# A change to a kernel

A Trainium2 kernel in raw Bass. Each change is traced through the code before it is run; then its result is given, and at the end why.

## The inputs

From the reference program:

~~~python
D_MODEL = 2048
BATCH = 1
SEQ = 256
DEPTH = 1
N_MEM = 256
EPS = 1e-6
DA_HEADS = 8
DA_QK_DIM = 64
DA_V_DIM = 2 * DA_QK_DIM
DA_ROT_DIM = DA_QK_DIM // 4
ROPE_THETA = 500000.0
Q_BLOCK = 128
RET_HEADS = 8
RET_QK_DIM = 64
RET_V_DIM = 128
RET_ROT_BASE = 10000.0
RET_CHUNK = 128
MEM_HEADS = 4
MEM_HEAD_DIM = 256
D_FF = 256 * (-(-(8 * D_MODEL) // (3 * 256)))
DA_Q_W = DA_HEADS * 2 * DA_QK_DIM
DA_K_W = DA_HEADS * 2 * DA_QK_DIM
DA_V_W = DA_HEADS * DA_V_DIM
RET_Q_W = RET_HEADS * RET_QK_DIM
RET_K_W = RET_HEADS * RET_QK_DIM
RET_V_W = RET_HEADS * RET_V_DIM
RET_G_W = RET_HEADS * RET_V_DIM
MEM_W = MEM_HEADS * MEM_HEAD_DIM
N_BRANCH = 3
GATE_W = N_BRANCH * D_MODEL
IN_SIZES = (DA_Q_W, DA_K_W, DA_V_W, RET_Q_W, RET_K_W, RET_V_W, RET_G_W, MEM_W, GATE_W)
IN_COLS = DA_Q_W + DA_K_W + DA_V_W + RET_Q_W + RET_K_W + RET_V_W + RET_G_W + MEM_W + GATE_W
kernel_name = 'hybrid_diffattn_retention_memxattn_swiglu'
_drawn_inputs = setup_inputs
def setup_inputs(seed: int = 0) -> dict:
    key = jax.random.key(seed)
    ks = jax.random.split(key, 32)
    f32 = jnp.float32
    def w(k, shape, fan_in):
        return jax.random.normal(k, shape, f32) * (fan_in ** -0.5)
    def gain(k, shape):
        return 1.0 + 0.02 * jax.random.normal(k, shape, f32)
    L, D = DEPTH, D_MODEL
    return {
        'x': jax.random.normal(ks[0], (BATCH, SEQ, D), f32),
        'mem': jax.random.normal(ks[1], (BATCH, N_MEM, D), f32),
        'positions': jnp.broadcast_to(jnp.arange(SEQ, dtype=jnp.int32)[None, :], (BATCH, SEQ)),
        'attn_norm_g': gain(ks[2], (L, D)),
        'w_in': w(ks[3], (L, D, IN_COLS), D),
        'da_q_norm_g': gain(ks[4], (L, DA_QK_DIM)),
        'da_k_norm_g': gain(ks[5], (L, DA_QK_DIM)),
        'da_lambda_q1': 0.1 * jax.random.normal(ks[6], (L, DA_QK_DIM), f32),
        'da_lambda_k1': 0.1 * jax.random.normal(ks[7], (L, DA_QK_DIM), f32),
        'da_lambda_q2': 0.1 * jax.random.normal(ks[8], (L, DA_QK_DIM), f32),
        'da_lambda_k2': 0.1 * jax.random.normal(ks[9], (L, DA_QK_DIM), f32),
        'da_subln_g': gain(ks[10], (L, DA_V_DIM)),
        'ret_norm_g': gain(ks[11], (L, RET_V_DIM)),
        'mem_norm_g': gain(ks[12], (L, D)),
        'w_mem_kv': w(ks[13], (L, D, 2 * MEM_W), D),
        'mem_q_norm_g': gain(ks[14], (L, MEM_HEAD_DIM)),
        'mem_k_norm_g': gain(ks[15], (L, MEM_HEAD_DIM)),
        'w_o_da': w(ks[16], (L, DA_V_W, D), DA_V_W),
        'w_o_ret': w(ks[17], (L, RET_V_W, D), RET_V_W),
        'w_o_mem': w(ks[18], (L, MEM_W, D), MEM_W),
        'w_out': w(ks[19], (L, D, D), D),
        'ffn_norm_g': gain(ks[20], (L, D)),
        'w_ffn_gate': w(ks[21], (L, D, D_FF), D),
        'w_ffn_up': w(ks[22], (L, D, D_FF), D),
        'w_ffn_down': w(ks[23], (L, D_FF, D), D_FF),
    }
def setup_inputs(seed=0):
    import zlib
    import numpy as np
    out = dict(_drawn_inputs(seed))
    spreads = {}
    factors = {'attn_norm_g': 2.802,
     'da_q_norm_g': 7.353,
     'da_k_norm_g': 6.263,
     'da_lambda_q1': 5.128,
     'da_lambda_k2': 8.0,
     'da_subln_g': 5.853,
     'ret_norm_g': 8.0,
     'mem_norm_g': 8.0,
     'mem_q_norm_g': 8.0,
     'mem_k_norm_g': 8.0,
     'ffn_norm_g': 4.287}
    for name, (base, spread) in spreads.items():
        noise = np.random.default_rng([zlib.crc32(name.encode()), seed]).standard_normal(out[name].shape)
        drawn = base * np.exp(spread * noise) if base else spread * noise
        out[name] = __import__('jax').numpy.asarray(drawn.astype(out[name].dtype))
    for name, factor in factors.items():
        out[name] = (out[name] * factor).astype(out[name].dtype)
    return out
~~~

## The kernel

This version passes the check below. Parts that the changes do not touch are left out, as marked.

~~~python
from contextlib import ExitStack
import numpy as np
import concourse.bass as bass
from concourse import mybir
F32 = mybir.dt.float32
F32R = mybir.dt.float32r
I32 = mybir.dt.int32
ALU = mybir.AluOpType
ACT = mybir.ActivationFunctionType
AX = mybir.AxisListType
P = 128
D = 2048
TB = 2
TOK = TB * P
NCOL = 512
KD = D // P
# ... lines 17 to 22 left out
D_FF = 5632
NF = D_FF // NCOL
DA_Q0, DA_K0, DA_V0 = 0, 1024, 2048
RT_Q0, RT_K0, RT_V0, RT_G0 = 3072, 3584, 4096, 5120
MQ0, GATE0 = 6144, 7168
# ... lines 28 to 36 stand in the diff
TWO_PI = (6.28125, 0.0019350051879882812, 3.019916050173085e-07)
ROUND = 12582912.0
def shape_constants():
    da = np.float32(DA_THETA) ** (-np.arange(DA_ROT // 2, dtype=np.float32) * np.float32(2.0) / np.float32(DA_ROT))
# ... lines 41 to 43 left out
def program(nc, x, mem, positions, w_in, da_q_norm_g, da_k_norm_g, da_lambda_q1, da_lambda_k1,
# ... lines 45 to 48 left out
    NROT = DA_ROT // 2 + RT_D // 2
    R1 = DA_ROT // 2
    with ExitStack() as ctx:
        def sb(name, shape, dt=F32):
# ... lines 53 to 70 stand in the diff
        g_cols = sb("g_cols", [P, 3 * KD])
        g_da = sb("g_da", [P, 2, DA_D])
        g_mem = sb("g_mem", [P, 2, MEM_D])
# ... lines 74 to 90 left out
        row_rstd = sb("row_rstd", [P, 3, TB])
        mx = sb("mx", [P, 4, 2])
        nmx = sb("nmx", [P, 4, 2])
# ... lines 94 to 99 stand in the diff
        pT = qn_flat[:, 0:768].rearrange("p (j c) -> p j c", j=2)
        osb = pm_flat[:, 0:512].rearrange("p (a c) -> p a c", a=2)
        ret_prod = pm_flat[:, 0:512].rearrange("p (n c) -> p n c", n=4)
# ... lines 103 to 105 left out
        tanh_g = qn[:, :, :, P:2 * P]
# ... lines 107 to 112 left out
        gt = proj[:, :, MQ0:MQ0 + NCOL]
        sg = proj[:, :, MQ0 + NCOL:MQ0 + 2 * NCOL]
        acc = [ctx.enter_context(nc.psum_tensor(f"acc{i}", [P, TB, NCOL], F32)) for i in range(2)]
        at = ctx.enter_context(nc.psum_tensor("at", [P, 4, 512], F32))
        loaded = [sem(f"loaded{i}") for i in range(RING)]
        hi_done, lo_done = sem("hi_done"), sem("lo_done")
        pair_used = sem("pair_used")
        acc_free = [sem(f"acc_free{i}") for i in range(2)]
        mem_in, x_in = [sem(f"mem_in{i}") for i in range(TB)], [sem(f"x_in{i}") for i in range(TB)]
        memT_in = [sem(f"memT_in{i}") for i in range(len(MEM_PIECES))]
        xT_in = [sem(f"xT_in{i}") for i in range(4)]
        x_again = sem("x_again")
        const_in = sem("const_in")
        gains_in = sem("gains_in")
        zeroed, masks = sem("zeroed"), sem("masks")
        row_sq, row_sum, row_mean, row_root = sem("row_sq"), sem("row_sum"), sem("row_mean"), sem("row_root")
        row_half = sem("row_half")
        col_ps, col_hi, col_lo = sem("col_ps"), sem("col_hi"), sem("col_lo")
        setup_v, setup_a = sem("setup_v"), sem("setup_a")
        end_done, end_added = sem("end_done"), sem("end_added")
        out_done = sem("out_done")
        def phase_sems(tag, names):
            return {n: sem(f"{tag}_{n}") for n in names}
        M = phase_sems("mem", "squared summed mean root normed values turned copied scored maxed negmax exped recip "
                              "weighed pT_ps pT ov hi lo".split())
        A = phase_sems("da", "squared summed mean root scaled gained rprod rot turned copied scored masked maxed "
                             "negmax exped recip lrecip second mixed pT_ps pT ov osq osum omean oroot onorm oT_ps "
                             "hi lo".split())
        R = phase_sems("ret", "decays tanh rprod rot turned copied scored weighed ov osq osum omean oroot onorm gmul "
# ... lines 142 to 147 stand in the diff
        w_in2, w_kv2, w_out2 = w_in[0], w_mem_kv[0], w_out[0]
        w_g2, w_u2, w_d2 = w_ffn_gate[0], w_ffn_up[0], w_ffn_down[0]
        @block.sync
        def _(sp):
            def load(w, row0, col0, g, s):
                if not (isinstance(g, int) and g < RING):
                    sp.wait_ge(lo_done, g - RING + 1)
                sp.dma_start(raw[:, s % RING], tiles(w, row0, col0)).then_inc(loaded[s % RING], 16)
            def load_chunk(w, row0, col0, g, s, n=KD // 2):
                for k in range(n):
                    load(w, row0 + 2 * P * k, col0, g + k, s + k)
            def const(dst, src, done):
                sp.dma_start(dst, src).then_inc(done, 16)
            def transposed(dst, src, k0, k1, done):
                sp.dma_start(dst[:, k0 // 8, k0 % 8:(k1 - 1) % 8 + 1, :],
                             src[k0 * P:k1 * P, :].rearrange("(k p) c -> p k c", p=P)).then_inc(done, 16)
            def mem_piece(n):
                transposed(memT, mem_t, *MEM_PIECES[n], memT_in[n])
            def rows(c0, src, t, done):
                sp.dma_start(proj[:, t, c0:c0 + D], src[0, t * P:(t + 1) * P, :]).then_inc(done[t], 16)
# ... lines 168 to 170 left out
            for g in range(1, 32):
# ... lines 172 to 177 left out
                if g in (21, 23, 24, 26):
                    n = (21, 23, 24, 26).index(g)
                    sp.wait_ge(row_sq, 2)
# ... lines 181 to 193 left out
            for gate, wo, g0 in ((GATE_MEM, w_o_mem, G_MB), (GATE_DA, w_o_da, G_DB), (GATE_RT, w_o_ret, G_RB)):
                with sp.Fori(1, 5) as n:
                    load_chunk(w_in2, 0, n * NCOL + (gate - NCOL), n * 12 + (g0 - 12), 0)
                    load_chunk(wo[0], 0, n * NCOL - NCOL, n * 12 + (g0 - 4), 8, 4)
                if gate == GATE_DA:
                    sp.wait_ge(A["lo"], 4)
                    for t in range(TB):
                        sp.dma_start(proj[:, t, 0:D], x[0, t * P:(t + 1) * P, :]).then_inc(x_again, 16)
            with sp.Fori(0, 4) as n:
# ... lines 203 to 222 stand in the diff
        def _(pool):
            nc.gpsimd.memset(ident[:], 0.0).then_inc(zeroed, 1)
            nc.gpsimd.memset(mask[:], 0.0).then_inc(zeroed, 1)
# ... lines 226 to 245 left out
            with pool.Fori(0, MEM_H) as i:
                head_roots(M["mean"], M["root"], i, 4)
            with pool.Fori(0, 4) as i:
                head_roots(A["mean"], A["root"], i, 16)
                head_roots(A["omean"], A["oroot"], i, 4)
# ... lines 251 to 256 stand in the diff
                act.wait_ge(loaded[s % RING],
                            (g // RING + 2) * 16 if isinstance(g, int) else g * 4 + (32 - 4 * (s % RING)))
                act.wait_ge(pair_used, g + 1)
                act.activation(w_hi[:, s % RING], raw[:, s % RING], ACT.Copy).then_inc(hi_done, 1)
            def row_squares(k, t, ready, c0):
                act.wait_ge(ready, 16)
                if k == 0:
                    act.wait_ge(col_lo, KD)
                else:
                    act.wait_ge(row_sq, t + 1)
                act.activation(proj[:, t, 2 * D:3 * D], proj[:, t, c0:c0 + D], ACT.Square,
                               accum_out=row_ss[:, k, t:t + 1]).then_inc(row_sq, 1)
            def high_input(norm, ks, dst, src):
                for k in ks:
                    act.activation(dst[:, k, :], src[:, k // 8, k % 8, :], ACT.Copy,
                                   scale=g_cols[:, norm * KD + k:norm * KD + k + 1]).then_inc(col_hi, 1)
            def high_columns(n0, ks, dst, scale, shift=0):
                for k in ks:
                    act.wait_ge(col_ps, n0 + k + 1 - 2 * KD)
                    act.activation(dst[:, (k + shift) % KD, :], at[:, k % 4, 0:TOK], ACT.Copy,
                                   scale=scale(k)).then_inc(col_hi, 1)
            def evacuate(g, p, norm, dst):
                act.wait_ge(pair_used, g + 1)
                for t in range(TB):
                    e = act.activation(dst[:, t], acc[p][:, t, :], ACT.Copy, scale=row_rstd[:, norm, t:t + 1])
                e.then_inc(acc_free[p], 1)
            act.wait_ge(zeroed, 4)
            act.activation(nmx[:, 0, 0:1], minus_half[:, 0:1], ACT.Copy)
            for s in range(RING):
                act.wait_ge(loaded[s], 16)
                act.activation(w_hi[:, s], raw[:, s], ACT.Copy).then_inc(hi_done, 1)
# ... lines 288 to 315 left out
            for s in range(16):
# ... lines 317 to 320 left out
                if s in (7, 15):
                    c0 = MQ0 + (s // 8) * NCOL
# ... lines 323 to 410 left out
            with act.Fori(0, 4) as i:
                for s in range(12):
                    if s == 0:
                        for j in range(2):
                            e = act.activation(dec[:, j, 0:256], rel[:], ACT.Exp,
                                               scale=sc[:, ds(i * 2 + (NROT + j), 1)])
                        e.then_inc(R["decays"], 1)
                        act.activation(tanh_g, proj[:, :, ds(i * 256 + RT_G0, 256)].rearrange(
                                           "p t (j d) -> p t j d", j=2), ACT.Tanh,
                                       scale=0.5).then_inc(R["tanh"], 1)
# ... lines 421 to 428 left out
                    if s == 10:
                        act.wait_ge(R["oT_ps"], i + 1)
                        act.activation(oT_hi[:, ds(i * 2, 2), :], at[:, 0, :].rearrange("p (a b) -> p a b", a=2),
                                       ACT.Copy).then_inc(R["hi"], 1)
# ... lines 433 to 443 left out
            def residual_squares(n):
                act.wait_ge(acc_free[n % 2], U_OUT + n // 2 + 2)
                act.wait_ge(row_sq, 4 + 2 * n)
                for t in range(TB):
                    act.activation(kvm[:, t, 0:NCOL], proj[:, t, n * NCOL:(n + 1) * NCOL], ACT.Square,
                                   accum_out=x2_ss[:, t, n:n + 1]).then_inc(row_sq, 1)
            def residual_columns(n):
                high_columns(3 * KD, range(4 * n, 4 * n + 4), hT_hi, lambda k: g_cols[:, 2 * KD + k:2 * KD + k + 1])
            for s in range(32):
                if s == 2:
                    high_columns(2 * KD, range(12, KD), oT_hi, lambda k: 0.5, 8)
                if s >= 8 and s % 8 == 1:
                    residual_squares(s // 8 - 1)
                if s >= 8 and s % 8 == 2:
# ... lines 458 to 496 stand in the diff
                ins.then_inc(s, 1)
                v.wait_ge(s, value)
            def low(g, s):
                v.wait_ge(hi_done, g + (RING + 1))
                v.tensor_tensor(w_lo[:, s % RING], raw[:, s % RING], w_hi[:, s % RING].bitcast(F32),
                                ALU.subtract).then_inc(lo_done, 1)
            def row_means(k):
                for t in range(TB):
                    v.wait_ge(row_sq, 2 * k + t + 1)
                    v.tensor_scalar(row_ms[:, k, t:t + 1], row_ss[:, k, t:t + 1], 1.0 / D, EPS, ALU.mult,
                                    ALU.add).then_inc(row_mean, 1)
            def low_columns(n0, ks, dst, hi, scale, shift=0):
                for k in ks:
                    v.wait_ge(col_hi, n0 + k + 1)
                    v.scalar_tensor_tensor(out=dst[:, (k + shift) % KD, :], in0=at[:, k % 4, 0:TOK], scalar=scale(k),
                                           in1=hi[:, (k + shift) % KD, :].bitcast(F32), op0=ALU.mult,
                                           op1=ALU.subtract).then_inc(col_lo, 1)
            def low_input(norm, ks, dst, hi, src):
                for k in ks:
                    v.wait_ge(col_hi, norm * KD + k + 1)
                    v.scalar_tensor_tensor(out=dst[:, k, :], in0=src[:, k // 8, k % 8, :],
                                           scalar=g_cols[:, norm * KD + k:norm * KD + k + 1],
                                           in1=hi[:, k, :].bitcast(F32), op0=ALU.mult,
                                           op1=ALU.subtract).then_inc(col_lo, 1)
            def mean_squares(src, n, width, i, X, summed, mean):
                step(v.tensor_reduce(ss[:, 0:n], src, AX.X, ALU.add), X[summed], i + 1)
                v.tensor_scalar(ms[:, 0:n], ss[:, 0:n], 1.0 / width, EPS, ALU.mult, ALU.add).then_inc(X[mean], 1)
            for p in range(2):
                v.nop().then_inc(acc_free[p], 1)
            for s in range(RING):
                v.wait_ge(hi_done, s + 1)
                v.tensor_tensor(w_lo[:, s], raw[:, s], w_hi[:, s].bitcast(F32), ALU.subtract).then_inc(lo_done, 1)
# ... lines 529 to 639 left out
            def gated(i, s, g0, u0, first, n0):
                if s == 11:
                    v.wait_ge(pair_used, i * 12 + (g0 + 12))
                    v.wait_ge(acc_free[0], i + (u0 + 2))
                    dst = kvm[:, :, ds(i * NCOL, NCOL)]
# ... lines 645 to 705 left out
            with v.Fori(0, 4) as i:
                for s in range(12):
                    if s == 0:
                        H = RT_D // 2
                        for t in range(TB):
# ... lines 711 to 716 left out
                            dst = qn[:, t, :, 0:128].rearrange("p k (j d) -> p k j d", j=2)
# ... lines 718 to 733 left out
                    if s == 7:
# ... lines 735 to 752 left out
                        v.tensor_tensor(o4, o4, tanh_g, ALU.mult).then_inc(R["gated"], 1)
                    if s == 10:
                        v.wait_ge(R["hi"], i + 1)
                        v.tensor_tensor(oT_lo[:, ds(i * 2, 2), :], at[:, 0, :].rearrange("p (a b) -> p a b", a=2),
                                        oT_hi[:, ds(i * 2, 2), :].bitcast(F32), ALU.subtract).then_inc(R["lo"], 1)
# ... lines 758 to 769 left out
            def residual(g, p, dst):
                v.wait_ge(pair_used, g + 1)
                v.tensor_tensor(dst, acc[p][:], dst, ALU.add).then_inc(acc_free[p], 1)
            v.wait_ge(x_again, 32)
            def residual_columns(n):
                low_columns(3 * KD, range(4 * n, 4 * n + 4), hT_lo, hT_hi,
                            lambda k: g_cols[:, 2 * KD + k:2 * KD + k + 1])
            for s in range(32):
                if s == 2:
                    low_columns(2 * KD, range(12, KD), oT_lo, oT_hi, lambda k: 0.5, 8)
                if s >= 8 and s % 8 == 2:
                    residual_columns(s // 8 - 1)
                if s % 8 == 7:
# ... lines 783 to 801 stand in the diff
                if s == 3:
                    v.wait_ge(row_sq, 4 + 8)
# ... lines 804 to 840 stand in the diff
                tok = slice(t * P, (t + 1) * P)
                for n, (a, w) in enumerate(((hi, w_hi), (hi, w_lo), (lo, w_hi))):
                    e = pe.matmul(acc[p][:, t, :], a[:, k0 + k, tok], w[:, s % RING, k, :],
                                  start=first and k == 0 and n == 0, stop=last and k == 1 and n == 2)
                return e
            def pair(g, s, hi, lo, k0, p, first, last, col=None):
                pe.wait_ge(lo_done, g + 1)
                if col is not None:
                    pe.wait_ge(col_lo, col)
# ... lines 850 to 853 left out
            def chunk_pair(g, s, hi, lo, k0, kk, nk, u, p, col=None):
                if kk == 0:
                    pe.wait_ge(acc_free[p], u + 1)
                e = pair(g, s, hi, lo, k0 + 2 * kk, p, kk == 0, kk == nk - 1, col)
                e.then_inc(pair_used, 1)
            def turn(out, src):
                return pe.transpose(out, src, ident[:])
            def turn_columns(n0, ks, src, c0):
                for k in ks:
                    pe.wait_ge(col_lo, n0 + k - 3)
# ... lines 864 to 998 left out
            for s in range(12):
# ... lines 1000 to 1002 left out
                if 1 <= s <= 4:
                    turn_columns(2 * KD, range(2 * s - 2, 2 * s), kvm, 0)
            turn_columns(2 * KD, range(8, 12), kvm, 0)
            for s in range(32):
                chunk_pair(G_OUT + s, s, oT_hi, oT_lo, 8 - 16 * (s % 8 > 3), s % 8, 8, U_OUT + s // 16, (s // 8) % 2,
                           2 * KD + 2 * s + 2 if s < 8 else None)
                if s == 1:
                    pe.wait_ge(merged, 8)
                    turn_columns(2 * KD, range(12, KD), kvm, 0)
                if s >= 8 and s % 8 == 0:
# ... lines 1013 to 1055 stand in the diff
        'mem_k_norm_g', 'w_o_da', 'w_o_ret', 'w_o_mem', 'w_out', 'w_ffn_gate', 'w_ffn_up', 'w_ffn_down']
def kernel(**inputs):
    import concourse.bacc as _bacc
# ... lines 1059 to 1075 left out
~~~

## The check

Each version is built for the chip and then run in the instruction-level simulator with its race detector on. The run must end, and the outputs must be finite and agree with the reference within bounds. A version can fail by a data race, a semaphore race, a deadlock, NaN or inf, wrong values, a read of memory that it has not written, or a refusal by the build. The simulator fills memory that was never written with NaN and refuses most reads of bytes that still belong to an earlier tile. The race detector takes semaphore waits and drains, with what follows from them, as order. Queue order serves between TensorE's matmuls and transposes, except in the row-tile case below; on another engine it does not order a compute instruction's write after an earlier compute instruction's read, whatever the distance. It also counts as data races, when nothing orders them, two engines on one PSUM bank and 32-partition quadrant, reads included; two matmuls from different row tiles of one tiling mode into one bank and quadrant; and two Pool instructions in which different Q7 cores both read or both write the same 16 partitions, the cores being counted from each operand's start partition. A wait on an engine's compute instruction covers its earlier compute instructions. Most reads of SBUF or PSUM bytes last written under another tensor's name are refused, padding included.

## Change 1, to the kernel above

~~~diff
--- before.py
+++ after.py
@@ -28,9 +28,14 @@
 GATE_DA, GATE_RT, GATE_MEM = GATE0, GATE0 + D, GATE0 + 2 * D
 RING = 4
 G_KV, G_MQ, G_PROJ, G_MB, G_DB, G_RB, G_OUT, G_F0, G_F = 0, 32, 48, 144, 192, 240, 288, 320, 336
-G_END = G_F + 24 * (NF - 1)
 U_KV, U_MQ, U_PROJ, U_MB, U_DB, U_RB, U_OUT, U_F0, U_F = 0, 2, 3, 9, 13, 17, 21, 23, 24
-U_END = U_F + 3 * (NF - 1)
+S, N = True, False
+GU = (N, S, N, S, S, N, S, N)
+KPAIR = (4, 0, 5, 1, 2, 6, 3, 7)
+UNIT_PART = (0, 1, 3, 4, 6, 8, 9, 11, 12, 13, 14, 15)
+PARTS, UNITS, SLOTS, RAWS, NS = 16, 12, 4, 3, 4
+ALIGN = 8
+N0, S0W, S0T, N1, S1W, S1T, S2W, S2T, N2, S3W, S3T, N3, D0, D1, D2, D3 = range(PARTS)
 MEM_PIECES = ((0, 2), (2, 4), (4, 8), (8, 12), (12, 16))
 NEG = -1.0e30
 FAR = 3.0e7
@@ -53,18 +58,6 @@
             return ctx.enter_context(nc.sbuf_tensor(name, shape, dt))
         def sem(name):
             return ctx.enter_context(nc.semaphore(name))
-        raw = sb("raw", [P, RING, 2, NCOL])
-        w_hi = sb("w_hi", [P, RING, 2, NCOL], F32R)
-        w_lo = sb("w_lo", [P, RING, 2, NCOL], F32R)
-        hT_hi = sb("hT_hi", [P, KD, TOK], F32R)
-        hT_lo = sb("hT_lo", [P, KD, TOK], F32R)
-        oT_hi = sb("oT_hi", [P, KD, TOK], F32R)
-        oT_lo = sb("oT_lo", [P, KD, TOK], F32R)
-        proj = sb("proj", [P, TB, GATE0])
-        kvm = sb("kvm", [P, TB, D])
-        sq = sb("sq", [P, TB, 2, 256])
-        qn = sb("qn", [P, TB, 2, 256])
-        pm = sb("pm", [P, 4, 384])
         ident = sb("ident", [P, P])
         mask = sb("mask", [P, P])
         rel = sb("rel", [P, 256])
@@ -94,6 +87,46 @@
         den = sb("den", [P, 4, 2])
         rden = sb("rden", [P, 4, 2])
         lrden = sb("lrden", [P, 2, 2])
+        sb("align", [P, ALIGN])
+        hT_hi = sb("hT_hi", [P, KD, TOK], F32R)
+        hT_lo = sb("hT_lo", [P, KD, TOK], F32R)
+        with ExitStack() as mixers:
+            def mixer(name, shape, dt=F32):
+                return mixers.enter_context(nc.sbuf_tensor(name, shape, dt))
+            raw = mixer("raw", [P, RING, 2, NCOL])
+            w_hi = mixer("w_hi", [P, RING, 2, NCOL], F32R)
+            w_lo = mixer("w_lo", [P, RING, 2, NCOL], F32R)
+            oT_hi = mixer("oT_hi", [P, KD, TOK], F32R)
+            oT_lo = mixer("oT_lo", [P, KD, TOK], F32R)
+            kvm = mixer("kvm", [P, TB, D])
+            proj = mixer("proj", [P, TB, GATE0])
+            sq = mixer("sq", [P, TB, 2, 256])
+            qn = mixer("qn", [P, TB, 2, 256])
+            pm = mixer("pm", [P, 4, 384])
+        def block4(name, dt=F32):
+            return sb(name, [P, 4, NCOL], dt)
+        aT_hi = sb("aT_hi", [P, 4, TOK], F32R)
+        aT_lo = sb("aT_lo", [P, 4, TOK], F32R)
+        down = [sb(f"down{n}", [P, TB, NCOL]) for n in range(2)]
+        f_hi2, f_hi3 = block4("f_hi2", F32R), block4("f_hi3", F32R)
+        f_lo2, f_lo3 = block4("f_lo2", F32R), block4("f_lo3", F32R)
+        f_hi0, f_hi1 = block4("f_hi0", F32R), block4("f_hi1", F32R)
+        f_lo0, f_lo1 = block4("f_lo0", F32R), block4("f_lo1", F32R)
+        f_raw0, f_raw1 = block4("f_raw0"), block4("f_raw1")
+        sb("rows_t0", [P, D])
+        f_raw2 = block4("f_raw2")
+        sum0 = block4("sum0")
+        sb("act_t0", [P, 2 * NCOL])
+        sb("rows_t1", [P, D])
+        sum1 = block4("sum1")
+        cmb_hi = sb("cmb_hi", [P, NS, 4, P], F32R)
+        sb("act_t1", [P, 2 * NCOL])
+        cmb_lo = sb("cmb_lo", [P, NS, 4, P], F32R)
+        u2 = sb("u2", [P, NCOL])
+        f_hi = (f_hi0, f_hi1, f_hi2, f_hi3)
+        f_lo = (f_lo0, f_lo1, f_lo2, f_lo3)
+        f_raw = (f_raw0, f_raw1, f_raw2)
+        sums = (sum0, sum1)
         sq_flat, qn_flat, pm_flat = (a[:].rearrange(r) for a, r in (
             (sq, "p t k d -> p (t k d)"), (qn, "p t k d -> p (t k d)"), (pm, "p b c -> p (b c)")))
         qkT = sq_flat.rearrange("p (j c) -> p j c", j=2)
@@ -142,6 +175,14 @@
                               "gated oT_ps hi lo".split())
         merged = sem("merged")
         ff_ps, ff_hi, ff_lo = sem("ff_ps"), sem("ff_hi"), sem("ff_lo")
+        f_loaded = [sem(f"f_loaded{n}") for n in range(RAWS)]
+        part_hi, part_lo, part_done = sem("part_hi"), sem("part_lo"), sem("part_done")
+        sum_a, sum_b, sum_done = sem("sum_a"), sem("sum_b"), sem("sum_done")
+        cmb_f, cmb_split = sem("cmb_f"), sem("cmb_split")
+        p1_out, u2_made, u3_made, u_done = sem("p1_out"), sem("u2_made"), sem("u3_made"), sem("u_done")
+        gate_sum, up_sum, silu_done, gated_up = sem("gate_sum"), sem("up_sum"), sem("silu_done"), sem("gated_up")
+        up_scaled = sem("up_scaled")
+        down_out, down_added = sem("down_out"), [sem(f"down_added{n}") for n in range(2)]
         block = ctx.enter_context(nc.Block())
         def tiles(w, row0, col0):
             return w[ds(row0, 2 * P), ds(col0, NCOL)].rearrange("(k p) n -> p k n", p=P)
@@ -203,20 +244,38 @@
                 load_chunk(w_out2, 0, n * NCOL, n * 8 + G_OUT, 0)
             load_chunk(w_g2, 0, 0, G_F0, 0)
             load_chunk(w_u2, 0, 0, G_F0 + 8, 8)
-            with sp.Fori(1, NF) as f:
-                g0 = f * 24 + (G_F - 24)
-                load_chunk(w_g2, 0, f * NCOL, g0, 0)
-                load_chunk(w_u2, 0, f * NCOL, g0 + 8, 8)
-                for n in range(4):
-                    load_chunk(w_d2, f * NCOL - NCOL, n * NCOL, g0 + (16 + 2 * n), 2 * n, 2)
+            sp.wait_ge(row_sq, 4 + 8)
+            def quad(f, u, first):
+                r, col = u % RAWS, f * NCOL
+                top = [f * NCOL + (k * P - NCOL) for k in (0, 2)]
+                if not (first and u < RAWS):
+                    sp.wait_ge(part_lo, f * PARTS + (UNIT_PART[u - RAWS] + 1 - PARTS - (PARTS if u < RAWS else 0)))
+                if u < 8:
+                    q = KPAIR[u]
+                    sp.dma_start(f_raw[r][:, 1:3], tiles(w_g2, 2 * P * q, col)).then_inc(f_loaded[r], 16)
+                    sp.dma_start(f_raw[r][:, 0:4:3], tiles(w_u2, 2 * P * q, col)).then_inc(f_loaded[r], 16)
+                else:
+                    for k in range(2):
+                        sp.dma_start(f_raw[r][:, 2 * k:2 * k + 2], tiles(w_d2, top[k], (u - 8) * NCOL)
+                                     ).then_inc(f_loaded[r], 16)
+            for u in range(UNITS):
+                quad(1, u, True)
+            with sp.Fori(2, NF) as f:
+                sp.compute_val(f * (4 * NCOL))
+                for u in range(UNITS):
+                    quad(f, u, False)
             for n in range(4):
-                load_chunk(w_d2, (NF - 1) * NCOL, n * NCOL, G_END + 2 * n, 2 * n, 2)
+                r = n % RAWS
+                sp.wait_ge(part_lo, (NF - 1) * PARTS + (UNIT_PART[UNITS - RAWS + n] + 1 - PARTS if n < RAWS else 1))
+                for k in range(0, 4, 2):
+                    sp.dma_start(f_raw[r][:, k:k + 2], tiles(w_d2, (NF - 1) * NCOL + k * P, n * NCOL)
+                                 ).then_inc(f_loaded[r], 16)
             for n in range(3):
-                sp.wait_ge(acc_free[n % 2], U_END + n // 2 + 2)
+                sp.wait_ge(end_added, n + 1)
                 sp.dma_start(out[0].rearrange("(t p) n -> p t n", p=P)[:, :, n * NCOL:(n + 1) * NCOL],
                              proj[:, :, n * NCOL:(n + 1) * NCOL]).then_inc(out_done, 16)
             for t in range(TB):
-                sp.wait_ge(end_added, t + 1)
+                sp.wait_ge(end_added, 4 + t)
                 sp.dma_start(out[0, t * P:(t + 1) * P, D - NCOL:D], proj[:, t, D - NCOL:D]).then_inc(out_done, 16)
             sp.wait_ge(out_done, 16 * 5)
         @block.gpsimd
@@ -251,6 +310,12 @@
             with pool.Fori(0, 4) as i:
                 head_roots(R["omean"], R["oroot"], i, 4)
             row_roots(2)
+            for n in range(2):
+                pool.nop().then_inc(down_added[n], 1)
+            for n in range(4 * (NF - 1)):
+                pool.wait_ge(down_out, n + 1)
+                pool.dma_start(proj[:, :, (n % 4) * NCOL:(n % 4 + 1) * NCOL], down[n % 2][:],
+                               accum_op=ALU.add).then_inc(down_added[n % 2], 16)
         @block.scalar
         def _(act):
             def high(g, s):
@@ -458,39 +523,87 @@
                     residual_columns(s // 8 - 1)
                 high(G_OUT + s, s)
             residual_squares(3)
-            def silu(g, u, f):
+            def silu(g):
                 act.wait_ge(pair_used, g + 1)
-                if f is not None:
-                    act.wait_ge(acc_free[1], u + 1)
                 for t in range(TB):
                     e = act.activation(sg[:, t], acc[0][:, t, :], ACT.Silu, scale=row_rstd[:, 2, t:t + 1])
                 e.then_inc(acc_free[0], 1)
-            def high_acts(f, dst):
+            def high_acts(f, dst, src):
                 act.wait_ge(ff_ps, f)
-                act.activation(dst[:, 0:4, :], at[:, 0:2, :].rearrange("p b (a c) -> p (b a) c", a=2),
-                               ACT.Copy).then_inc(ff_hi, 1)
+                act.activation(dst[:, 0:4, :], src.rearrange("p b (a c) -> p (b a) c", a=2), ACT.Copy).then_inc(ff_hi, 1)
             for s in range(16):
                 if s == 2:
                     residual_columns(3)
                 if s == 8:
                     act.wait_ge(row_root, 6)
-                    silu(G_F0 + 7, U_F0, None)
+                    silu(G_F0 + 7)
+                if s == 12:
+                    act.wait_ge(cmb_f, 5)
+                    act.activation(cmb_hi[:], sums[1][:].rearrange("p q (c m) -> p q c m", c=4),
+                                   ACT.Copy).then_inc(cmb_split, 1)
                 high(G_F0 + s, s)
-            def feed_forward(f, s):
-                if s == 3:
-                    high_acts(f, oT_hi)
-                if s == 8:
-                    silu(f * 24 + (G_F - 24 + 7), f * 3 + (U_F - 3), f)
-                high(f * 24 + (G_F - 24 + s), s)
-            with act.Fori(1, NF - 1) as f:
-                for s in range(24):
-                    feed_forward(f, s)
-            for s in range(24):
-                if s == 19:
-                    high_acts(NF, hT_hi)
-                feed_forward(NF - 1, s)
-            for s in range(4):
-                high(G_END + s, s)
+            def turn_free(f, p):
+                if isinstance(f, int) and f == 1 and p < SLOTS:
+                    act.wait_ge(pair_used, G_F0 + (16 if p >= 2 else 0))
+                else:
+                    act.wait_ge(part_done, f * PARTS + (p + 1 - SLOTS - PARTS))
+            def quad_loaded(f, u):
+                act.wait_ge(f_loaded[u % RAWS], f * (32 * UNITS // RAWS) + 32 * (u // RAWS + 1 - UNITS // RAWS))
+            def high_whole(f, p, u):
+                quad_loaded(f, u)
+                turn_free(f, p)
+                act.activation(f_hi[p % SLOTS][:], f_raw[u % RAWS][:], ACT.Copy).then_inc(part_hi, 1)
+            def high_three(f, p, u):
+                quad_loaded(f, u)
+                turn_free(f, p)
+                act.activation(f_hi[p % SLOTS][:, 0:3], f_raw[u % RAWS][:, 1:4], ACT.Copy).then_inc(part_hi, 1)
+            def high_sums(f, p, i):
+                act.wait_ge(sum_done, f * NS + (i + 1 - NS))
+                turn_free(f, p)
+                act.activation(f_hi[p % SLOTS][:], sums[i % 2][:], ACT.Copy).then_inc(part_hi, 1)
+            def down_copy(f, n):
+                act.wait_ge(part_done, f * PARTS + (D0 + n + 1 - PARTS))
+                act.wait_ge(down_added[n % 2], f * 32 + (16 * (n // 2) - 31))
+                act.activation(down[n % 2][:], at[:, 2 * (n % 2):2 * (n % 2) + 2, :], ACT.Copy).then_inc(down_out, 1)
+            def feed_forward(f, first):
+                def down_before(n):
+                    if not first:
+                        down_copy(f - 1, n)
+                down_before(0)
+                high_whole(f, N0, 0)
+                down_before(1)
+                high_three(f, S0W, 1)
+                down_before(2)
+                high_sums(f, S0T, 0)
+                down_before(3)
+                high_acts(f, aT_hi, at[:, 0:2, :])
+                high_whole(f, N1, 2)
+                high_three(f, S1W, 3)
+                high_sums(f, S1T, 1)
+                high_three(f, S2W, 4)
+                high_sums(f, S2T, 2)
+                high_whole(f, N2, 5)
+                high_three(f, S3W, 6)
+                high_sums(f, S3T, 3)
+                high_whole(f, N3, 7)
+                high_whole(f, D0, 8)
+                act.wait_ge(part_done, f * PARTS + (S3W + 1 - PARTS))
+                act.activation(sg[:, 0], at[:, 0, :], ACT.Copy).then_inc(p1_out, 1)
+                high_whole(f, D1, 9)
+                high_whole(f, D2, 10)
+                high_whole(f, D3, 11)
+                act.wait_ge(gate_sum, f)
+                for t in range(TB):
+                    e = act.activation(sg[:, t], sg[:, t], ACT.Silu, scale=row_rstd[:, 2, t:t + 1])
+                e.then_inc(silu_done, 1)
+            feed_forward(1, True)
+            with act.Fori(2, NF) as f:
+                feed_forward(f, False)
+            for n in range(4):
+                down_copy(NF - 1, n)
+                if n == 1:
+                    high_acts(NF, hT_hi, acc[0][:])
+                high_whole(NF, n, n)
         @block.vector
         def _(v):
             def step(ins, s, value):
@@ -783,19 +896,31 @@
                     n = s // 8
                     residual(G_OUT + s, n % 2, proj[:, :, n * NCOL:(n + 1) * NCOL])
                 low(G_OUT + s, s)
-            def activations(g, u, f):
+            def activations(g, u):
                 v.wait_ge(pair_used, g + 1)
                 v.wait_ge(acc_free[0], u + 2)
-                if f is not None:
-                    v.wait_ge(ff_ps, f)
                 for t in range(TB):
                     e = v.scalar_tensor_tensor(out=gt[:, t], in0=acc[1][:, t, :], scalar=row_rstd[:, 2, t:t + 1],
                                                in1=sg[:, t], op0=ALU.mult, op1=ALU.mult)
                 e.then_inc(acc_free[1], 1)
-            def low_acts(f, dst, hi):
+            def low_acts(f, dst, hi, src):
                 v.wait_ge(ff_hi, f)
-                v.tensor_tensor(dst[:, 0:4, :], at[:, 0:2, :].rearrange("p b (a c) -> p (b a) c", a=2),
+                v.tensor_tensor(dst[:, 0:4, :], src.rearrange("p b (a c) -> p (b a) c", a=2),
                                 hi[:, 0:4, :].bitcast(F32), ALU.subtract).then_inc(ff_lo, 1)
+            whole = sums[0][:].rearrange("p b (k c) -> p (b k) c", c=TOK)
+            pairs = sums[0][:].rearrange("p q (k c) -> p q k c", k=2)
+            mixed = sums[1][:].rearrange("p q (c m) -> p q c m", c=4)
+            def combine():
+                v.wait_ge(col_lo, 4 * KD)
+                step(v.tensor_tensor(whole, hT_hi[:, 0:2 * NS, :].bitcast(F32), hT_lo[:, 0:2 * NS, :].bitcast(F32),
+                                     ALU.add), cmb_f, 1)
+                a11, a12 = pairs[:, :, 0, 0:P], pairs[:, :, 1, 0:P]
+                a21, a22 = pairs[:, :, 0, P:2 * P], pairs[:, :, 1, P:2 * P]
+                v.tensor_tensor(mixed[:, :, 3], a11, a21, ALU.subtract).then_inc(cmb_f, 1)
+                step(v.tensor_tensor(mixed[:, :, 0], a22, a21, ALU.subtract), cmb_f, 3)
+                step(v.scalar_tensor_tensor(out=mixed[:, :, 1], in0=mixed[:, :, 0], scalar=-1.0, in1=a11, op0=ALU.mult,
+                                            op1=ALU.subtract), cmb_f, 4)
+                v.tensor_tensor(mixed[:, :, 2], a12, mixed[:, :, 1], ALU.add).then_inc(cmb_f, 1)
             for s in range(16):
                 if s == 2:
                     residual_columns(3)
@@ -804,37 +929,101 @@
                     step(v.tensor_reduce(row_ss[:, 2, :], x2_ss[:], AX.X, ALU.add), row_sum, 1)
                     v.tensor_scalar(row_ms[:, 2, :], row_ss[:, 2, :], 1.0 / D, EPS, ALU.mult,
                                     ALU.add).then_inc(row_mean, 1)
+                if s == 10:
+                    combine()
+                if s == 14:
+                    v.wait_ge(cmb_split, 1)
+                    v.tensor_tensor(cmb_lo[:], mixed, cmb_hi[:].bitcast(F32), ALU.subtract).then_inc(cmb_split, 1)
                 if s == 15:
                     v.wait_ge(row_root, 6)
-                    activations(G_F0 + s, U_F0, None)
+                    activations(G_F0 + s, U_F0)
                 low(G_F0 + s, s)
-            def feed_forward(f, s):
-                if s == 3:
-                    low_acts(f, oT_lo, oT_hi)
-                if s == 15:
-                    activations(f * 24 + (G_F - 24 + s), f * 3 + (U_F - 3), f)
-                if s in (17, 19, 21, 23):
-                    n = (s - 17) // 2
-                    residual(f * 24 + (G_F - 24 + s), n % 2, proj[:, :, n * NCOL:(n + 1) * NCOL])
-                low(f * 24 + (G_F - 24 + s), s)
-            with v.Fori(1, NF - 1) as f:
-                for s in range(24):
-                    feed_forward(f, s)
-            for s in range(24):
-                if s == 19:
-                    low_acts(NF, hT_lo, hT_hi)
-                feed_forward(NF - 1, s)
-            for s in range(8):
-                if s == 7:
-                    for t in range(TB):
-                        v.wait_ge(end_done, t + 1)
-                        v.tensor_tensor(proj[:, t, D - NCOL:D], acc[1][:, t, :], proj[:, t, D - NCOL:D],
-                                        ALU.add).then_inc(end_added, 1)
-                elif s % 2 == 1:
-                    n = s // 2
-                    residual(G_END + s, n % 2, proj[:, :, n * NCOL:(n + 1) * NCOL])
-                if s < 4:
-                    low(G_END + s, s)
+            def low_whole(f, p, u):
+                v.wait_ge(part_hi, f * PARTS + (p + 1 - PARTS))
+                v.tensor_tensor(f_lo[p % SLOTS][:], f_raw[u % RAWS][:], f_hi[p % SLOTS][:].bitcast(F32),
+                                ALU.subtract).then_inc(part_lo, 1)
+            def low_three(f, p, u):
+                v.wait_ge(part_hi, f * PARTS + (p + 1 - PARTS))
+                v.tensor_tensor(f_lo[p % SLOTS][:, 0:3], f_raw[u % RAWS][:, 1:4], f_hi[p % SLOTS][:, 0:3].bitcast(F32),
+                                ALU.subtract).then_inc(part_lo, 1)
+            def low_sums(f, p, i):
+                v.wait_ge(part_hi, f * PARTS + (p + 1 - PARTS))
+                v.tensor_tensor(f_lo[p % SLOTS][:], sums[i % 2][:], f_hi[p % SLOTS][:].bitcast(F32),
+                                ALU.subtract).then_inc(part_lo, 1)
+            def sum_first(f, i, u):
+                r, t = f_raw[u % RAWS], sums[i % 2]
+                v.wait_ge(f_loaded[u % RAWS], f * (32 * UNITS // RAWS) + 32 * (u // RAWS + 1 - UNITS // RAWS))
+                v.tensor_tensor(t[:, 0:2], r[:, 1:4:2], r[:, 0:1].to_broadcast([P, 2, NCOL]),
+                                ALU.add).then_inc(sum_a, 1)
+            def sum_rest(f, i, u):
+                r, t, n = f_raw[u % RAWS], sums[i % 2], f * NS + (i + 1 - NS)
+                v.wait_ge(sum_a, n)
+                step(v.tensor_tensor(t[:, 2], t[:, 0], r[:, 3], ALU.add), sum_b, n)
+                v.tensor_tensor(t[:, 3], t[:, 2], r[:, 2], ALU.add).then_inc(sum_done, 1)
+            def products_out(f):
+                v.wait_ge(p1_out, f)
+                v.wait_ge(part_done, f * PARTS + (S3T + 1 - PARTS))
+                step(v.tensor_tensor(u2[:], at[:, 1, :], sg[:, 0], ALU.add), u2_made, f)
+                v.tensor_tensor(gt[:, 0], at[:, 2, :], u2[:], ALU.add)
+                step(v.tensor_tensor(sg[:, 1], at[:, 3, :], u2[:], ALU.add), u3_made, f)
+                v.tensor_tensor(gt[:, 1], at[:, 2, :], sg[:, 1], ALU.add).then_inc(u_done, 1)
+            def gate_and_up(f):
+                v.wait_ge(part_done, f * PARTS + (N3 + 1 - PARTS))
+                v.wait_ge(u_done, f)
+                v.tensor_tensor(sg, acc[0][:], sg, ALU.add).then_inc(gate_sum, 1)
+                v.tensor_tensor(gt, acc[1][:], gt, ALU.subtract).then_inc(up_sum, 1)
+            def multiply(f):
+                v.wait_ge(up_sum, f)
+                v.wait_ge(silu_done, f)
+                for t in range(TB):
+                    e = v.scalar_tensor_tensor(out=gt[:, t], in0=gt[:, t], scalar=row_rstd[:, 2, t:t + 1],
+                                               in1=sg[:, t], op0=ALU.mult, op1=ALU.mult)
+                e.then_inc(gated_up, 1)
+            def feed_forward(f):
+                sum_first(f, 0, 1)
+                low_whole(f, N0, 0)
+                sum_rest(f, 0, 1)
+                low_three(f, S0W, 1)
+                low_sums(f, S0T, 0)
+                sum_first(f, 1, 3)
+                low_acts(f, aT_lo, aT_hi, at[:, 0:2, :])
+                low_whole(f, N1, 2)
+                sum_rest(f, 1, 3)
+                low_three(f, S1W, 3)
+                sum_first(f, 2, 4)
+                low_sums(f, S1T, 1)
+                sum_rest(f, 2, 4)
+                low_three(f, S2W, 4)
+                sum_first(f, 3, 6)
+                low_sums(f, S2T, 2)
+                low_whole(f, N2, 5)
+                sum_rest(f, 3, 6)
+                low_three(f, S3W, 6)
+                low_sums(f, S3T, 3)
+                low_whole(f, N3, 7)
+                low_whole(f, D0, 8)
+                low_whole(f, D1, 9)
+                products_out(f)
+                low_whole(f, D2, 10)
+                gate_and_up(f)
+                low_whole(f, D3, 11)
+                multiply(f)
+            with v.Fori(1, NF) as f:
+                feed_forward(f)
+            for n in range(4):
+                if n == 2:
+                    low_acts(NF, hT_lo, hT_hi, acc[0][:])
+                low_whole(NF, n, n)
+            for n in range(3):
+                rows = proj[:, :, n * NCOL:(n + 1) * NCOL]
+                v.wait_ge(part_done, (NF - 1) * PARTS + n + 1)
+                v.wait_ge(down_added[n % 2], 32 * (NF - 1) - 16 * (n < 2) + 1)
+                v.tensor_tensor(rows, at[:, 2 * (n % 2):2 * (n % 2) + 2, :], rows, ALU.add).then_inc(end_added, 1)
+            v.wait_ge(down_added[1], 32 * (NF - 1) + 1)
+            for t in range(TB):
+                rows = proj[:, t, D - NCOL:D]
+                v.wait_ge(end_done, t + 1)
+                v.tensor_tensor(rows, at[:, 2 + t, :], rows, ALU.add).then_inc(end_added, 1)
         @block.tensor
         def _(pe):
             def three_passes(s, hi, lo, k0, p, k, t, first, last):
@@ -1013,43 +1202,106 @@
                     n = s // 8 - 1
                     pe.wait_ge(acc_free[n % 2], U_OUT + n // 2 + 2)
                     turn_columns(3 * KD, range(4 * n, 4 * n + 4), proj, 0)
-            def turn_acts(drained):
-                pe.wait_ge(acc_free[1], drained)
+            def turn_acts(dst):
                 for k in range(4):
                     for t in range(TB):
                         c0 = (k % 2) * 256 + t * P
-                        e = turn(at[:, k // 2, c0:c0 + P], gt[:, t, k * P:(k + 1) * P])
+                        e = turn(dst[:, k // 2, c0:c0 + P], gt[:, t, k * P:(k + 1) * P])
                 e.then_inc(ff_ps, 1)
             for s in range(16):
                 chunk_pair(G_F0 + s, s, hT_hi, hT_lo, 0, s % 8, 8, U_F0, s // 8, 3 * KD + 2 * s + 2 if s < 8 else None)
                 if s == 1:
                     pe.wait_ge(acc_free[1], U_F0 + 1)
                     turn_columns(3 * KD, range(12, KD), proj, 0)
-            def feed_forward(f, s):
-                g, u = f * 24 + (G_F - 24 + s), f * 3 + (U_F - 3)
-                if s < 16:
-                    chunk_pair(g, s, hT_hi, hT_lo, 0, s % 8, 8, u, s // 8)
+            def split_ready(f, p):
+                pe.wait_ge(part_lo, f * PARTS + (p + 1 - PARTS))
+            def product(dst, hi, lo, p, b, first, last):
+                whi, wlo = f_hi[p % SLOTS], f_lo[p % SLOTS]
+                pe.matmul(dst, hi, whi[:, b, :], start=first, stop=False)
+                pe.matmul(dst, hi, wlo[:, b, :], start=False, stop=False)
+                return pe.matmul(dst, lo, whi[:, b, :], start=False, stop=last)
+            def block_a(t, k):
+                return hT_hi[:, k, t * P:(t + 1) * P], hT_lo[:, k, t * P:(t + 1) * P]
+            def combined(i, c):
+                return cmb_hi[:, i, c, :], cmb_lo[:, i, c, :]
+            def plain(f, p, q, first, last):
+                split_ready(f, p)
+                for k in range(2):
+                    for n, b in enumerate((1 + k, 3 * k)):
+                        for t in range(TB):
+                            e = product(acc[n][:, t, :], *block_a(t, 2 * q + k), p, b, first and k == 0, last and k == 1)
+                e.then_inc(part_done, 1)
+            def fast_weights(f, p, i):
+                split_ready(f, p)
+                product(at[:, 0, :], *block_a(0, 2 * i), p, 0, i == 0, i == NS - 1)
+                product(acc[0][:, 0, :], *block_a(0, 2 * i + 1), p, 1, False, False)
+                product(acc[1][:, 0, :], *combined(i, 2), p, 2, False, False).then_inc(part_done, 1)
+            def fast_sums(f, p, i):
+                split_ready(f, p)
+                product(at[:, 2, :], *combined(i, 0), p, 0, i == 0, i == NS - 1)
+                product(at[:, 3, :], *combined(i, 3), p, 1, i == 0, i == NS - 1)
+                product(at[:, 1, :], *combined(i, 1), p, 2, i == 0, i == NS - 1)
+                product(acc[0][:, 1, :], *block_a(1, 2 * i + 1), p, 3, False, False).then_inc(part_done, 1)
+            def down_chunk(f, p, n, hi, lo):
+                split_ready(f, p)
+                for k in range(4):
+                    for t in range(TB):
+                        e = product(at[:, 2 * (n % 2) + t, :], hi[:, k, t * P:(t + 1) * P],
+                                    lo[:, k, t * P:(t + 1) * P], p, k, k == 0, k == 3)
+                e.then_inc(part_done, 1)
+            def feed_forward(f, first):
+                if first:
+                    pe.wait_ge(acc_free[0], U_F0 + 2)
+                    pe.wait_ge(acc_free[1], U_F0 + 2)
                 else:
-                    if s == 16:
-                        pe.wait_ge(ff_lo, f)
-                    n = (s - 16) // 2
-                    chunk_pair(g, s, oT_hi, oT_lo, 0, s % 2, 2, u + (1 + n // 2), n % 2)
-                if s == 2:
-                    turn_acts(f * 3 + (U_F - 2))
-            with pe.Fori(1, NF - 1) as f:
-                for s in range(24):
-                    feed_forward(f, s)
-            for s in range(24):
-                feed_forward(NF - 1, s)
-                if s == 17:
-                    turn_acts(U_END - 1)
+                    pe.wait_ge(gated_up, f - 1)
+                    pe.wait_ge(down_out, f * 4 - 5)
+                turn_acts(at)
+                plain(f, N0, KPAIR[0], True, False)
+                pe.wait_ge(ff_lo, f)
+                if first:
+                    pe.wait_ge(cmb_split, 2)
+                else:
+                    pe.wait_ge(down_out, f * 4 - 4)
+                fast_weights(f, S0W, 0)
+                fast_sums(f, S0T, 0)
+                plain(f, N1, KPAIR[2], False, False)
+                fast_weights(f, S1W, 1)
+                fast_sums(f, S1T, 1)
+                fast_weights(f, S2W, 2)
+                fast_sums(f, S2T, 2)
+                plain(f, N2, KPAIR[5], False, False)
+                fast_weights(f, S3W, 3)
+                fast_sums(f, S3T, 3)
+                plain(f, N3, KPAIR[7], False, True)
+                pe.wait_ge(u_done, f)
+                down_chunk(f, D0, 0, aT_hi, aT_lo)
+                down_chunk(f, D1, 1, aT_hi, aT_lo)
+                if not first:
+                    if isinstance(f, int):
+                        pe.wait_ge(gated_up, f)
+                        turn_acts(acc[0])
+                pe.wait_ge(down_out, f * 4 - 3)
+                down_chunk(f, D2, 2, aT_hi, aT_lo)
+                pe.wait_ge(down_out, f * 4 - 2)
+                down_chunk(f, D3, 3, aT_hi, aT_lo)
+            feed_forward(1, True)
+            with pe.Fori(2, NF - 1) as f:
+                feed_forward(f, False)
+            feed_forward(NF - 1, False)
             pe.wait_ge(ff_lo, NF)
-            for s in range(7):
-                chunk_pair(G_END + s, s, hT_hi, hT_lo, 0, s % 2, 2, U_END + s // 4, (s // 2) % 2)
-            pe.wait_ge(lo_done, G_END + 8)
+            for n in range(3):
+                if n < 2:
+                    pe.wait_ge(down_out, 4 * (NF - 1) - 1 + n)
+                else:
+                    pe.wait_ge(end_added, 1)
+                down_chunk(NF, n, n, hT_hi, hT_lo)
+            pe.wait_ge(end_added, 2)
+            split_ready(NF, 3)
             for t in range(TB):
-                for k in range(2):
-                    e = three_passes(7, hT_hi, hT_lo, 2, 1, k, t, False, True)
+                for k in range(4):
+                    e = product(at[:, 2 + t, :], hT_hi[:, k, t * P:(t + 1) * P], hT_lo[:, k, t * P:(t + 1) * P], 3, k,
+                                k == 0, k == 3)
                 e.then_inc(end_done, 1)
 _INS = ['x', 'mem', 'positions', 'w_in', 'da_q_norm_g', 'da_k_norm_g', 'da_lambda_q1', 'da_lambda_k1',
         'da_lambda_q2', 'da_lambda_k2', 'da_subln_g', 'ret_norm_g', 'w_mem_kv', 'mem_q_norm_g',
~~~

### Trace

1. The diff, hunk by hunk.
- Constants: the 24-chunk ring is replaced by 16 parts per block, 12 load units, 4 split slots and 3 raw slots.
- Allocation: the mixer tensors go into a scope that closes. aT, down, f_hi, f_lo, f_raw, sums, cmb and u2 are laid over them, with unused placeholders.
- Semaphores: f_loaded, part_*, sum_*, cmb_*, down_* and product semaphores are new.
- SP: new `quad` loads and new final waits. Pool: accumulating DMAs from `down` into proj.
- ACT, DVE, PE: new feed-forward with a seven-product scheme on k-pairs 0 to 3, plain products on pairs 4 to 7, and down products in `at`.

2. Overlay, in KiB from raw. Old: raw 0, w_hi 16, w_lo 32, oT_hi 48, oT_lo 64, kvm 80, proj 96, sq 152, qn 156, pm 160 to 166. New: aT 0-8, down 8-16, f_hi2/3 16-32, f_lo2/3 32-48, f_hi0/1 48-64, f_lo0/1 64-80, f_raw0/1 80-96, rows_t0 96-104, f_raw2 104-112, sum0 112-120, act_t0 120-124, rows_t1 124-132, sum1 132-140, cmb_hi 140-148, act_t1 148-152, cmb_lo 152-160, u2 160-162. proj row t1 starts at 96+28=124, and column 6144 is 24 KiB into a row, so the live proj rows and sg/gt sit exactly under placeholders. The new end, 162, is below 166; growth is the 32-byte `align`.

3. Do first writes race with old owners? f_raw0/1 replace kvm: SP waits `row_sq, 4 + 8`, the last ACT square into kvm. f_hi0/1 replace oT: `turn_free` waits pair_used 320, all output pairs. f_hi2/3 wait for 336, all F0 pairs. The f_lo writes follow through part_hi. aT_hi replaces raw slot 0 after ff_ps 1; PE waited acc_free[1]=25, set by `activations` after DVE's low for s=12 and s=13, and those waited on hi_done. Closed. Older users of the proj middle, sq and pm are partly in omitted lines.

4. Algebra. Raw blocks are r0=B12, r1=B11, r2=B21, r3=B22, by `[:, 1:3]` for gate and `[:, 0:4:3]` for up. Sums: t0=B11+B12, t1=B22+B12, t2=t0+B22, t3=t2+B21. Mixed: m0=A22-A21, m1=A21-A22-A11, m2=A12+m1, m3=A11-A21.
Gate row 0: A11·B11+A12·B21. Gate row 1: A22·t3+m3·t1+m1·t2+A11·B11; the B12 and B22 terms cancel, leaving A21·B11+A22·B21.
Up row 0: m2·B22-(m0·t0+m1·t2+A11·B11)=A11·B12+A12·B22. Up row 1: minus (m0·t0+m3·t1+m1·t2+A11·B11)=A21·B12+A22·B22.
The odd signs are resolved by `gt = acc[1] - gt`. Plain uses b=1+k for gate and 3k for up, which matches the layout.

5. Accumulation flags. N0 starts all four acc banks; N3 stops them. at[0..3] each start at i==0 and have one bank each. The Trainium skill's PSUM page says a start clears the whole bank's bits per quadrant; no bank holds two open groups. Closed.

6. Part order is N0,S0W,S0T,N1,S1W,S1T,S2W,S2T,N2,S3W,S3T,N3,D0..D3 on ACT, DVE and PE alike. Slot reuse: f=2,p=0 waits part_done 32-19=13, which is D0 of f=1, slot 0. Raw reuse: f=2,u=0 waits part_lo 14, unit 9. f=1,u=3 waits 1. The final n=3 waits 161, part 0 of the tail.
f_loaded: 32 per unit, 128 per f per slot; f=1,u=0 expects 32; the tail f=11 expects 1312 for n<3 and 1344 for n=3. The next unit on a slot is issued only after the previous low, so no wait is met by foreign increments. `sum_rest` reads precede the matching `low_three`, so part_lo covers them.

7. Is a sum buffer overwritten while DVE's own earlier read is unordered? `sum_first(f,2,4)` writes sum0 after `low_sums(S0T)`. Loading unit 4 only implies part_lo of S0W, which is too early. However `sum_rest(f,1,3)` waits sum_a from `sum_first(f,1,3)`, issued after that low; the wait covers it. `sum_first(f,3,6)` on sum1 follows `low_sums(S1T)`, then the `step` wait on sum_b inside `sum_rest(f,2,4)`. Across f, `products_out` waits part_done of S3T. For f=1, cmb_lo's read of sum1 is covered by the sum_a wait; combine's reads of sum0 by cmb_split 1.

8. Combine: cmb_f goes 1,2,3,4,5 and each dependent read follows its step. ACT reads at 5, DVE writes cmb_lo after cmb_split 1, PE waits 2. Closed.

9. PSUM banks. D0,D2 use at 0,1; D1,D3 use 2,3. D2 waits down_out 4f-3 (D0 copied), D3 waits 4f-2, the next transposes 4f-1, the fast products 4f. P1 is copied from bank 0 after S3W, while S3T writes 1,2,3. D0 waits u_done, after DVE's reads. N0 waits gated_up f-1 before acc is restarted. ff_lo precedes bank 0's restart. No bank has two engines at once.

10. SBUF products. u2 and u3 are stepped; u_done precedes both in-place sums; gate_sum, silu_done and up_sum order the rest. ACT's write of sg row 0 follows S3W, whose PE stream waited gated_up f-1. gt is rewritten only after S3T, later than the transposes. Each DVE operation has one PSUM input.

11. Deadlock at the last body f=10? PE after D1 waits gated_up 10. DVE reaches `multiply` after low D3, whose high needs only N3 done; ACT then does Silu after gate_sum. PE transposes into acc[0], then D2 waits for D0's copy, which ACT makes first. high_acts(11) finds ff_ps 11 already issued. D3 waits for D1's copy, before high_acts. In the steady body, ACT copies n=0..3 interleaved with parts whose slots are already released. No cycle.

12. Accumulating DMA. Pool issue is the legal kind (SWDGE), SBUF to SBUF, shapes [P,2,512]. The skill's DMA page says an accumulate must wait for earlier accesses of the same bytes. down_copy(f,n) waits 32f+16(n//2)-31: 1, 1, 17, 17, then 33; so the buffer's previous DMA has fully landed, and the same columns use the same buffer. The final waits are 305 for n<2 and 321 otherwise, with totals 1+320. That page also advises a DMA semaphore be 0 at first use; here a nop adds 1 first. Arithmetic remains unambiguous, since each threshold is one above a full multiple of 16; a builder objection cannot be shown from the code.

13. Tail: part 0 waits down_out 39, part 1 waits 40, part 2 waits end_added 1, the last waits 2. DVE reads bank 2 at end_done 1 while PE writes bank 3. SP waits end_added 1,2,3,4,5. hT is overwritten after ff_ps 11, past all its readers. Blocks: F0 is 0, bodies 1 to 10, down rows 0 to 9, tail row block 10. Complete.

14. No failure was found. The riskiest new access is the reuse of sum0 by `sum_first(f,2,4)`, closed by `v.wait_ge(sum_a, n)`. Remaining doubt rests on the offset DMA semaphore, `compute_val` and omitted overlay users. The forecast is a pass.

Verdict before the run: it passes the check (chance of passing: 82 in 100).

### Result

The version deadlocked.

~~~text
DeadlockException: Deadlock detected!
simulate(): machine quiescent with 44 timeline(s) still parked — deadlock:
  core 0 I-2413: parked on SemWait { wait: SyncWait { sync_type: semaphore, id: 100, ant_name: Some("loaded0"), wait_mode: sem_ge_imm, wait_value: Some(1360), wait_reg: None }, receive_overhead_ns: 4 }
  core 0 I-3721: parked on SemWait { wait: SyncWait { sync_type: semaphore, id: 104, ant_name: Some("hi_done"), wait_mode: sem_ge_imm, wait_value: Some(337), wait_reg: None }, receive_overhead_ns: 7 }
  core 0 I-6697: parked on SemWait { wait: SyncWait { sync_type: semaphore, id: 108, ant_name: Some("acc_free1"), wait_mode: sem_ge_imm, wait_value: Some(25), wait_reg: None }, receive_overhead_ns: 29 }
[cut]
~~~

## Trying a fix

The message, cut after three waits, shows ACT at `loaded0` >= 1360, DVE at `hi_done` >= 337 and PE at `acc_free1` >= 25. `high(g, s)` waits for (g // 4 + 2) * 16, so 1360 belongs to g = 332, the F0 loop at s = 12: it prepares chunk 336. `low` at that g asks for 332 + 5 = 337. The change removed the ring loads from `G_F` on. Chunks 0 to 335 raise `loaded0` only to 84 * 16 = 1344 and allow 336 `hi_done` counts. DVE therefore never reaches `activations` at s = 15, which gives PE its 25. Both F0 loops must stop the look-ahead RING chunks early, while keeping their s = 12, 14 and 15 work. Loading four dummy chunks would revive an unused ring over reassigned bytes. No other printed ring call reaches beyond 335.

~~~diff
--- before.py
+++ after.py
@@ -542,5 +542,6 @@
                     act.activation(cmb_hi[:], sums[1][:].rearrange("p q (c m) -> p q c m", c=4),
                                    ACT.Copy).then_inc(cmb_split, 1)
-                high(G_F0 + s, s)
+                if s < 16 - RING:
+                    high(G_F0 + s, s)
             def turn_free(f, p):
                 if isinstance(f, int) and f == 1 and p < SLOTS:
@@ -938,5 +939,6 @@
                     v.wait_ge(row_root, 6)
                     activations(G_F0 + s, U_F0)
-                low(G_F0 + s, s)
+                if s < 16 - RING:
+                    low(G_F0 + s, s)
             def low_whole(f, p, u):
                 v.wait_ge(part_hi, f * PARTS + (p + 1 - PARTS))
~~~

The last calls, at g = 331, prepare chunk 335, so `hi_done` and `lo_done` end at 336, enough for every F0 pair. ACT now enters the new body earlier, but `turn_free` still waits for 320 or 336 pairs. The write of `aT_hi` over `raw` still follows the last `low` through `acc_free[1]` and `ff_ps`. The remaining risk is in code that never ran: overlays with left-out users, the offset `down_added` counts and numeric bounds. Chance of passing: 77 in 100.

The patched version stopped with an error in the simulator.

~~~text
RuntimeError: Attempt to update semaphore #233 down_added0 in software dma but it must start at 0 and instead its value is 1
~~~

### A second try, on top of the first

The first fault is gone: the run passes the ring waits, and a second fault that the deadlock hid now shows. The message names `down_added0`, updated by a software DMA while its value is 1. The Pool code issues `pool.nop().then_inc(down_added[n], 1)` on both semaphores before its accumulating DMAs, and such a semaphore must start at 0. Step 12 of the trace noted the offset but found no proof of an objection. A repair has to drop both nops and lower every threshold by that one. In `down_copy` -31 becomes -32, which gives 0, 0, 16, 16, then 32 and up. The final DVE waits become 304 for n < 2, and 320 for n = 2 and for the last rows. Ten blocks with two DMAs per buffer give exactly 320. Lowering no threshold would leave waits for 321 that nothing meets.

~~~diff
--- before.py
+++ after.py
@@ -311,6 +311,4 @@
                 head_roots(R["omean"], R["oroot"], i, 4)
             row_roots(2)
-            for n in range(2):
-                pool.nop().then_inc(down_added[n], 1)
             for n in range(4 * (NF - 1)):
                 pool.wait_ge(down_out, n + 1)
@@ -565,5 +563,5 @@
             def down_copy(f, n):
                 act.wait_ge(part_done, f * PARTS + (D0 + n + 1 - PARTS))
-                act.wait_ge(down_added[n % 2], f * 32 + (16 * (n // 2) - 31))
+                act.wait_ge(down_added[n % 2], f * 32 + (16 * (n // 2) - 32))
                 act.activation(down[n % 2][:], at[:, 2 * (n % 2):2 * (n % 2) + 2, :], ACT.Copy).then_inc(down_out, 1)
             def feed_forward(f, first):
@@ -1020,7 +1018,7 @@
                 rows = proj[:, :, n * NCOL:(n + 1) * NCOL]
                 v.wait_ge(part_done, (NF - 1) * PARTS + n + 1)
-                v.wait_ge(down_added[n % 2], 32 * (NF - 1) - 16 * (n < 2) + 1)
+                v.wait_ge(down_added[n % 2], 32 * (NF - 1) - 16 * (n < 2))
                 v.tensor_tensor(rows, at[:, 2 * (n % 2):2 * (n % 2) + 2, :], rows, ALU.add).then_inc(end_added, 1)
-            v.wait_ge(down_added[1], 32 * (NF - 1) + 1)
+            v.wait_ge(down_added[1], 32 * (NF - 1))
             for t in range(TB):
                 rows = proj[:, t, D - NCOL:D]
~~~

Only DMAs now raise the two semaphores, so each starts at 0 and moves in steps of 16. Every wait still covers the same finished DMAs. The DMA that takes a count from 304 to 320 follows `down_copy`'s own wait for 304, so the final wait at 304 does not race. New is a wait for 0 on first use, which is met at once. The later body, the tail and the numeric bounds remain untested by a completed run, which keeps real doubt. Chance of passing: 80 in 100.

The patched version passed the check.

The run confirms both repairs together: the look-ahead ends with the ring, and the DMA semaphores start at 0. It does not test either guard or any threshold alone, and the patched version was not run on a chip. The patch cures both faults, adds no order and keeps the whole change. The second forecast says that each semaphore "moves in steps of 16". It totals 16 per DMA, but the engines raise it by 1 each as they finish.

## Why change 1 failed

The rule of the hang comes from the code: a wait cannot exceed the increments issued, and `high` and `low` both work RING chunks ahead. Before the change, `load_chunk(w_g2, 0, f * NCOL, g0, 0)` at f = 1 loaded chunks 336 to 343, and the first four of them, 336 to 339, fed the last four rounds of the F0 loops.

A chip would hang too, since nothing left in the program raises either count to its wait.

The second fault has its own rule. The Trainium skill's page on DMA says that a DMA's semaphore must be 0 at its first use, and the simulator enforces this for the Pool queue's software DMAs. Consistent arithmetic in the later waits does not meet that rule. The change brought in both the accumulating DMAs and their semaphores, so nothing protected these lines before. The retained `v.nop().then_inc(acc_free[p], 1)` is no such case, since no DMA raises `acc_free`.

The trace in hindsight. Step 3 went wrong. It relied on `activations` running "after DVE's low for s=12 and s=13, and those waited on hi_done", and took that wait as met. Neither the supply of `hi_done` nor of `loaded` was counted. Step 11 looked for a cycle only in the new feed-forward bodies and never walked the surviving F0 loops.

The printed code was enough. `low` waits `g + (RING + 1)`, and `high` waits `(g // RING + 2) * 16`, while the diff removes every `load` after chunk 335. The old tail showed the proper stop: eight chunks were loaded at G_END, but `high(G_END + s, s)` ran only for s in range(4).

Step 3's conclusion that `aT_hi` safely replaces raw slot 0 rested on that unreachable order. In the patched version the same chain starts from the `low` calls up to s = 11.

Step 12 went wrong as well. It noted the page's rule that a DMA semaphore be 0 at first use, set it against the added `nop` increment, and then took consistent arithmetic as enough for a pass, though step 14 kept the offset as a doubt. The second run refused exactly that offset.

To carry over. When a change removes a stage that a software pipeline preloads for, compare the final count of each producer semaphore with the highest wait in the loops that remain, lookahead included. See that every semaphore raised by the Pool queue's software DMAs stands at 0 when its first DMA uses it, even where each threshold would allow for an offset.
